# A change to a kernel

A Trainium2 kernel in raw Bass. Each change is traced through the code before it is run; then its result is given, and at the end why.

## The inputs

From the reference program:

~~~python
D_MODEL = 1024
BATCH = 1
SEQ = 256
DEPTH = 2
HEAD_DIM = 64
ATTN_SCALE = HEAD_DIM ** -0.5
SWA_HEADS = D_MODEL // 128
SWA_KV_HEADS = SWA_HEADS // 4
SWA_GROUP = SWA_HEADS // SWA_KV_HEADS
SWA_WINDOW = 128
SWA_BLOCK = 128
SC_WIDTH = D_MODEL // 2
SC_KSIZE = 3
MOBA_HEADS = D_MODEL // 128
MOBA_BLOCK = 256
MOBA_TOPK = 3
MOBA_QCHUNK = 32
N_ALIBI_HEADS = SWA_HEADS + MOBA_HEADS
FFN_HIDDEN = -(-8 * D_MODEL // (3 * 256)) * 256
ALPHA = (2 * DEPTH) ** 0.25
BETA = (8 * DEPTH) ** -0.25
LN_EPS = 1e-5
A_Q = SWA_HEADS * HEAD_DIM
A_KV = SWA_KV_HEADS * HEAD_DIM
C_QKV = MOBA_HEADS * HEAD_DIM
PROJ_SIZES = (A_Q, A_KV, A_KV,
              SC_WIDTH, SC_WIDTH, SC_WIDTH,
              C_QKV, C_QKV, C_QKV,
              D_MODEL, D_MODEL, D_MODEL)
PROJ_SPLITS = tuple(int(s) for s in np.cumsum(PROJ_SIZES)[:-1])
PROJ_WIDTH = int(sum(PROJ_SIZES))
CTX_LEN = 256
GRID_W = 64
EPS = 1e-6
HALF = 0.5
D_FF = 2816
N_ADA = 9
CONV_CH = 384
CONV_K = 31
N_HEADS = 8
def setup_inputs(seed=0):
    out = dict(first_inputs(seed))
    for name, value in second_inputs(seed + 1).items():
        if name != "x":
            out[name + "_2"] = value
    return out
def setup_inputs(seed=0):
    import zlib
    import numpy as np
    out = dict(_drawn_inputs(seed))
    spreads = {}
    factors = {'attn_sinks': 8.0,
     'ctx_2': 4.66,
     'g_ffn1_2': 8.0,
     'g_mix_2': 8.0,
     'b_dw_2': 32.433,
     'ln_g_conv_2': 46.503,
     'ln_b_conv_2': 51.507,
     'b_pw_conv_2': 32.049,
     'g_qnorm_2': 8.0,
     'w_uq_2': 2.749,
     'g_kvnorm_2': 8.0,
     'b_fourier_2': 31.445,
     'b_bgate_2': 24.105,
     'g_ffn2_2': 8.0,
     'g_final_2': 7.764}
    for name, (base, spread) in spreads.items():
        noise = np.random.default_rng([zlib.crc32(name.encode()), seed]).standard_normal(out[name].shape)
        drawn = base * np.exp(spread * noise) if base else spread * noise
        out[name] = jnp.asarray(drawn.astype(out[name].dtype))
    for name, factor in factors.items():
        out[name] = (out[name] * factor).astype(out[name].dtype)
    return out
~~~

## The kernel

This version passes the check below. Parts that the changes do not touch are left out, as marked.

~~~python
from contextlib import ExitStack
import numpy as np
import concourse.bass as bass
from concourse import mybir
ALU = mybir.AluOpType
ACT = mybir.ActivationFunctionType
F32 = mybir.dt.float32
F32R = mybir.dt.float32r
AX_X = mybir.AxisListType.X
P = 128
L = 2
D = 1024
DT = D // P
S = 256
QT = S // P
HD = 64
H = 8
FF = 2816
FT = FF // P
CHUNKS = [8, 8, FT - 16]
CHUNKS2 = [8, FT - 16, 8]
EARLY = 12
ALPHA = (2 * L) ** 0.25
# ... lines 24 to 31 left out
LN_EPS = 1e-5
EPS = 1e-6
SLOTS = 4
# ... lines 35 to 37 left out
CT = 3
# ... lines 39 to 41 left out
QK = HD + ROPE
QLT, KVT = 3, 2
# ... lines 44 to 56 left out
        self.sum, self.root, self.inverse, self.spread, self.tiles = sum_, root, inverse, spread, tiles
DOWN = Follow(1, 2, 1, 2, {2: [0], 3: [1, 2], 4: [3], 5: [4, 5], 6: [6], 7: [7]})
# ... lines 59 to 91 left out
        elif name in ("fdown102", "bout0", "fdown202"):
# ... lines 93 to 107 left out
        self.start, self.count, self.kt, self.offset = {}, {}, [], []
# ... lines 109 to 133 left out
class Tally:
    def __init__(self, eng, sem):
        self.eng, self.sem, self.n, self.per, self.it = eng, sem, 0, 0, 0
    def add(self, ins, k=1):
        ins.then_inc(self.sem, k)
        self.n += k
        return ins
    def wait(self, k=0):
        self.n += k
        self.eng.wait_ge(self.sem, self.n + self.per * self.it)
    def enter(self, it, per):
        self.it, self.per, self.at = it, per, self.n
    def leave(self, iters):
        assert self.n - self.at == self.per, (self.sem, self.n - self.at, self.per)
        self.n += self.per * (iters - 1)
        self.it = self.per = 0
# ... lines 150 to 193 left out
def program(nc, xT, ctxT, w_stream, w_ada, c_d, par1_d, par2_d, cst0_d, cst1_d, cst2_d, dft_d, out):
    plan = Plan()
    U = plan.start
    T2 = 2 * S
    with ExitStack() as ctx:
        def sem(name):
            return ctx.enter_context(nc.semaphore(name))
        def sb(where, name, shape, dt=F32):
            return where.enter_context(nc.sbuf_tensor(name, shape, dt))
# ... lines 203 to 213 left out
        tok = sb(ctx, "tok", [P, 2, 4])
        small = sb(ctx, "small", [P, 5, H * QT])
        smallc = sb(ctx, "smallc", [P, 3, H * QT])
        ident, ones = cst0[:, 0:P], cst0[:, P:2 * P]
# ... lines 218 to 242 left out
        lg = sb(one, "lg", [P, 2 * H, S])
# ... lines 244 to 250 left out
        x1, x1hi, x1lo = h[:, :, S:T2], uhi[:, :, S:T2], ulo[:, :, S:T2]
        y1hi, y1lo = yhi[:, 0:DT, S:T2], ylo[:, 0:DT, S:T2]
# ... lines 253 to 271 left out
        xsum = pt1[:, 1, 0:S]
        rs1, rs2, rs3 = pt1[:, 0, 0:S], pp[:, 3, :], spare[:, :]
        cdev = spare[:, :]
        banks = [ctx.enter_context(nc.psum_tensor(f"bank{b}", [P, 512], F32)) for b in range(SLOTS)]
        aux = ctx.enter_context(nc.psum_tensor("aux", [P, 4, 512], F32))
        banks += [aux[:, b, :] for b in range(4)]
        def p1(name, l, n):
            at, _ = PAR1[name]
            return par1[:, at + l * n:at + (l + 1) * n]
# ... lines 281 to 291 left out
        def in_group(i, first, n=GROUP):
# ... lines 293 to 297 left out
        s_used = sem("unit_used")
# ... lines 299 to 308 left out
        s_val = sem("dve_value_ready")
        s_dop = sem("dve_operand_ready")
        s_split = sem("act_split_ready")
        s_sread = sem("scores_read")
        s_prob = sem("probs_ready")
        s_outv = sem("out_ready")
        s_aval = sem("act_value_ready")
        s_mid = sem("first_block_out")
        s_ahi = sem("act_high_ready")
        s_sq = sem("squares_ready")
        s_nsq = sem("norm_squares_ready")
# ... lines 320 to 325 stand in the diff
        s_hhigh = sem("half_high_ready")
        s_hlow = sem("half_low_ready")
        s_stat = sem("sum_ready")
        s_mean = sem("token_value_ready")
        s_score = sem("scores_ready")
# ... lines 331 to 348 left out
        def after(u):
            return s_free[u % SLOTS], plan.freed(u) + 1
# ... lines 351 to 354 left out
        def _(sp):
# ... lines 356 to 380 left out
            for name, n in plan.count.items():
                per = 8 if name.startswith("bm") else SLOTS
                first = SLOTS if U[name] == 0 else 0
# ... lines 384 to 401 left out
        def _(pool):
            free = {"up00": ("merge0", 23), "up10": ("merge1", 23), "fup200": ("bout0c", 0)}
            seams = {"fup102": (0, 1), "fup200": (0, 1), "fup202": (0, 1), "fup112": (1, 0)}
            added, squared = Tally(pool, s_add), Tally(pool, s_hsq)
            def add_squares(s):
                cols = slice(s * S, (s + 1) * S)
                for m in range(DT):
                    if m > 1:
                        added.wait()
                    squared.wait(1)
                    if m:
                        ins = nc.gpsimd.tensor_tensor(big1[:, 0, cols], big1[:, 0, cols], big1[:, m, cols], ALU.add)
                        if m < DT - 1:
# ... lines 415 to 420 stand in the diff
                if name in free:
                    stage, j = free[name]
                    pool.wait_ge(*after(U[stage] + j))
                if name == "fup100":
                    pool.wait_ge(s_mid, DT)
                def load(r, i):
                    n = P * D
                    at = (first + r) * n
                    src = w_ada[at:at + n] if i is None else w_ada[bass.ds(per * n * i + at, n)]
                    to = ring(name)[r]
                    pool.dma_start(to, src.rearrange("(p a b) -> p a b", p=P,
                                                     a=to.shape[1])).then_inc(s_ada_land[r], 16)
                if first:
# ... lines 434 to 444 stand in the diff
        def _(act):
            val, stat, turned, head, applied = (Tally(act, s) for s in (s_val, s_stat, s_turned, s_head, s_applied))
            sc = nc.scalar
            def high(u, it=0, per=0):
                if u >= plan.units:
# ... lines 450 to 453 left out
                n = plan.kt[u] * P
                sc.copy(whi[:, u % SLOTS, 0:n], raw[:, u % SLOTS, 0:n]).then_inc(s_high, 1)
            def stream(u0, n, per, evac, tallies=(), then=None, ahead=False):
                iters = n // per
                if then is not None:
                    for j in range(n):
                        evac(j % per, j // per)
                        high(u0 + j + AHEAD)
                        then(j)
                    return
                def body(i):
                    for j in range(per):
                        if ahead:
                            high(u0 + j + AHEAD, i, per)
                        evac(j, i)
                        if not ahead:
                            high(u0 + j + AHEAD, i, per)
                repeat(act, iters - 1, body, tallies)
                for j in range(per):
                    if ahead:
                        high(u0 + n - per + j + AHEAD)
                    evac(j, iters - 1)
                    if not ahead:
                        high(u0 + n - per + j + AHEAD)
            def done(u0, j, i, per):
                act.wait_ge(s_used, u0 + j + per * i + 1)
            def bank(u0, j):
                return banks[(u0 + j) % SLOTS]
            def pair(u0, j):
                return banks[(u0 + j) % 2]
            def read(u0, j):
                return s_free[(u0 + j) % SLOTS]
# ... lines 486 to 492 left out
            def exp1(g, k):
# ... lines 494 to 497 left out
                for qt, cols in enumerate((slice(at, at + P), slice(at + P, at + TRI))):
                    sc.activation(logits[:, cols], logits[:, cols], ACT.Exp, bias=sm[:, 1, n + qt:n + qt + 1],
                                  scale=HD ** -0.5, accum_out=sm[:, 2, n + qt:n + qt + 1]).then_inc(s_aval, 1)
# ... lines 501 to 506 left out
            def high1(g, half):
                head.wait(1)
                j = 2 * (g % 2) + half
                sc.copy(y1((0, 8)[g // 2] + j)[0], banks[2 + half][:, 0:S]).then_inc(s_ahi, 1)
            def attend1(i):
# ... lines 512 to 516 left out
                if i == CONV_HIGH_AT:
                    val.wait(1)
                    sc.copy(y1hi[:, 4:8, :], bbb[:, 8:12, :]).then_inc(s_ahi, 1)
                for g, k in in_group(i, 5):
                    exp1(g, k)
            def hidden(name, c0, c1, sg, hid, ht, then=None, tile=0):
                u0 = U[name]
                sc.preload_act_table(ACT.Silu)
                def evac(j, i):
                    k = j // 2
                    if j % 2 == 0:
                        done(u0, j, i, 4)
                        sc.activation(sg(k)[:, c0:c1], bank(u0, j)[:, c0:c1], ACT.Silu).then_inc(read(u0, j), 1)
                    else:
                        act.wait_ge(*after_at(u0, j, i, 4))
                        sc.copy(ht[:, 2 * i + (tile + k), c0:c1], hid(k)[:, c0:c1]).then_inc(s_ahi, 1)
                stream(u0, plan.count[name], 4, evac, then=then, ahead=name[-1] != "0")
            def squares1(m):
                val.wait(1)
                sc.activation(lg[:, m:m + 2, :], x1[:, m:m + 2, :], ACT.Square).then_inc(s_nsq, 1)
# ... lines 537 to 547 stand in the diff
                    gm, bm = g[:, m:m + 1], b[:, m:m + 1]
                    sc.activation(x1hi[:, m, :], lg[:, m, :], ACT.Identity, bias=bm, scale=gm)
                    sc.activation(x1[:, m, :], lg[:, m, :], ACT.Identity, bias=bm, scale=gm).then_inc(s_ahi, 1)
            def half_square(s, m, u0=None):
                if u0 is not None:
                    act.wait_ge(*after(u0 + m))
                cols = slice(s * S, (s + 1) * S)
                ins = sc.activation(big1[:, m, cols], h[:, m, cols], ACT.Square)
                ins.then_inc(s_nsq if u0 is None else s_hsq, 1)
            def half_root(s, at):
                stat.wait(1)
                sc.activation(tok[:, 1, QT * s:QT * s + QT], aux[:, at:at + QT, 0], ACT.Sqrt, bias=rms_eps,
                              scale=1.0 / D).then_inc(s_aval, 1)
            def half_shift(l, which, s, m):
                applied.wait(1)
                cols = slice(s * S, (s + 1) * S)
                sc.activation(uhi[:, m, cols], big1[:, m, cols], ACT.Identity,
                              bias=mods(l, 3 * which)[:, m, s:s + 1]).then_inc(s_hhigh, 1)
            def to_second(j):
# ... lines 567 to 575 left out
                if j in (7, 8):
                    for m in range(4 * (j - 7), 4 * (j - 6)):
                        if m % 2 == 0:
                            val.wait(1)
                        sc.activation(h[:, m, S:T2], lg[:, m, :], ACT.Identity, bias=b[:, m:m + 1],
                                      scale=g[:, m:m + 1]).then_inc(s_mid, 1)
# ... lines 582 to 590 left out
            for l in range(L):
# ... lines 592 to 594 left out
                for j in range(18):
# ... lines 596 to 600 left out
                    elif j >= 14:
                        t, first = j % 2, j - j % 2
                        sc.copy(vc[:, t, (first - 14) * P:(first - 12) * P],
                                bank(u0, first)[:, t * S:(t + 1) * S]).then_inc(read(u0, first + 1 - t), 1)
                    else:
                        sc.copy(dst[j], bank(u0, j)[:, 0:S]).then_inc(read(u0, j), 1)
                u1 = U[f"bbb{l}"]
                if l == 0:
                    act.wait_ge(s_const, 6 * 16)
                    act.wait_ge(s_c, 16)
                    sc.activation(cs[:, :, :], cs[:, :, :], ACT.Silu).then_inc(s_aval, 1)
                sc.preload_act_table(ACT.Exp)
                for i in range(BESIDE_UNITS):
# ... lines 614 to 616 left out
                    sc.copy(to, pair(u1, i)[:, 0:S]).then_inc(read(u1, i), 1)
# ... lines 618 to 620 left out
                def gate_rows(i):
                    for br in range(3):
                        rows = gates[br][:, 4 * i:4 * i + 4, :]
                        sc.activation(rows, rows, ACT.Sigmoid).then_inc(s_gate, 1)
                gate_rows(0)
                def evac_m(j, i):
                    if j % 3 == 2:
                        val.wait(1)
                        sc.copy(x1hi[:, 4 * i + j // 3, :], lg[:, 3 + (j // 3) % 2, :]).then_inc(s_ahi, 1)
# ... lines 630 to 637 stand in the diff
                        half_root(0, 0)
                    hidden(f"up{l}{c}", 0, S, lambda k: lg[:, k, :], lambda k: lg[:, 2 + k, :], y1hi,
                           beside_shift(2) if l == L - 1 and c == 2 else None)
                    if l == L - 1 and c == 0:
                        def beside_squares(j):
                            for m in ((0, 1) if j == 0 else (j + 1,) if j < DT - 1 else ()):
                                half_square(0, m)
# ... lines 645 to 654 stand in the diff
            def update(u0, c0):
                def evac(j, i):
                    if 4 * i + j:
                        square(4 * i + j - 1, c0, u0)
                stream(u0, 8, 4, evac)
            def norm2(l, which, c0, ready):
                sc.preload_act_table(ACT.Sqrt)
                square(DT - 1, c0, ready)
                stat.wait(1)
                sc.activation(tok[:, 1, c0 // P:4], aux[:, c0 // P:4, 0], ACT.Sqrt, bias=rms_eps,
                              scale=1.0 / D).then_inc(s_aval, 1)
                if which is None:
                    return
                for m in range(DT):
                    val.wait(1)
                    for s in range(c0 // S, 2):
                        cols = slice(s * S, (s + 1) * S)
                        ins = sc.activation(uhi[:, m, cols], big1[:, m, cols], ACT.Identity,
                                            bias=mods(l, 3 * which)[:, m, s:s + 1])
# ... lines 674 to 677 left out
                def then(j):
                    if j == 0:
                        half_square(s, DT - 1, U[before])
                    if silu and j == f.root - 1:
                        sc.preload_act_table(ACT.Sqrt)
                    if j == f.root:
                        half_root(s, QT * s)
                        if silu:
                            sc.preload_act_table(ACT.Silu)
                    for m in f.tiles.get(j, ()):
                        half_shift(l, which, s, m)
                return then
            def seam(one_, other, s, l, which):
                sc.preload_act_table(ACT.Sqrt)
                stream(U[one_], 8, 4, lambda j, i: None, then=lambda j: half_square(s, j - 1, U[one_]) if j else None)
                first = follow(l, which, s, DOWN, one_)
                def then(j):
                    if j:
                        half_square(1 - s, j - 1, U[other])
                    first(j)
                stream(U[other], 8, 4, lambda j, i: None, then=then)
            def ffn2(l, f, which, before):
                up, down = f"fup{f}{l}", f"fdown{f}{l}"
# ... lines 701 to 715 left out
            def attention2(l):
# ... lines 717 to 719 left out
                def exp(n):
# ... lines 721 to 723 left out
                    sc.activation(pp[:, n % 2, 0:nk], banks[4 + n % 2][:, 0:nk], ACT.Exp, bias=small[:, 1, at:at + 1],
                                  scale=QK ** -0.5, accum_out=small[:, 2, at:at + 1]).then_inc(s_aval, 1)
# ... lines 726 to 772 left out
            for l in range(L):
# ... lines 774 to 858 left out
                def evac_g2(j, i):
                    if j % 2 == 0:
                        br, m = (1, 0)[j % 4 // 2], 2 * i + j // 4
                        done(u3, j, i, 8)
                        sc.activation(pp[:, j // 2, c0:T2], bank(u3, j)[:, c0:T2], ACT.Sigmoid,
                                      bias=bg[:, bass.ds(br * DT + m, 1)]).then_inc(read(u3, j), 1)
# ... lines 865 to 879 left out
        def _(dve):
            ve = nc.vector
            step = Tally(dve, s_dve)
            aval, ahi, mean, score, nsq, hhigh = (Tally(dve, s) for s in (s_aval, s_ahi, s_mean, s_score, s_nsq, s_hhigh))
# ... lines 884 to 890 left out
            def stream(u0, n, per, evac, tallies=(), then=None, ahead=False):
# ... lines 892 to 912 left out
            def done(u0, j, i, per):
                dve.wait_ge(s_used, u0 + j + per * i + 1)
            def bank(u0, j):
                return banks[(u0 + j) % SLOTS]
            def read(u0, j):
                return s_free[(u0 + j) % SLOTS]
            def rest(dst, src, hi):
                ve.tensor_tensor(dst, src, hi.bitcast(F32), ALU.subtract).then_inc(s_split, 1)
            def chained(ins):
# ... lines 922 to 927 stand in the diff
                ahi.wait(1)
                rest(x1lo[:, m, :], x1[:, m, :], x1hi[:, m, :])
            for u in range(2, AHEAD):
                low(u)
            def ada(name, j, i):
                first, per, loads, before = plan.ada[name]
                for o in range(2 * per):
                    if o * 4 // (2 * per) != j:
                        continue
# ... lines 937 to 941 left out
                    if not (isinstance(i, int) and first + o + i == 0):
                        dve.wait_ge(s_ada_sum, 2 * per * i + (2 * first + o))
                    out_ = waste2 if name[0] == "f" else waste1
                    ve.tensor_tensor_reduce(out_, ring(name)[r],
                                            cs[:, s, :].rearrange("p (a b) -> p a b", a=out_.shape[1]), 1.0, 0.0,
                                            ALU.mult, ALU.add, sums[:, o:o + 1]).then_inc(s_ada_sum, 1)
                if j == 3:
                    dve.wait_ge(s_ada_sum, 2 * per * i + 2 * (first + per))
                    ve.tensor_tensor(
# ... lines 951 to 953 left out
                        .to_broadcast([P, per, 2]), ALU.add).then_inc(s_ada_mod, 1)
# ... lines 955 to 1036 left out
            def hidden(name, c0, c1, sg, hid, hi, lo, then=None, tile=0):
                u0 = U[name]
                def evac(j, i):
                    k = j // 2
                    if j % 2:
                        dve.wait_ge(*after_at(u0, j - 1, i, 4))
                        done(u0, j, i, 4)
                        ve.tensor_tensor(hid(k)[:, c0:c1], sg(k)[:, c0:c1], bank(u0, j)[:, c0:c1],
                                         ALU.mult).then_inc(read(u0, j), 1)
                        ahi.wait(1)
                        t = 2 * i + (tile + k)
                        rest(lo[:, t, c0:c1], hid(k)[:, c0:c1], hi[:, t, c0:c1])
                    if name in plan.ada:
                        ada(name, j, i)
                stream(u0, plan.count[name], 4, evac, [(ahi, 2)], then, ahead=name[-1] != "0")
            def diagonal(dst, value, n):
                ve.tensor_tensor(dst.rearrange("p (t c) -> p t c", t=n), ident.unsqueeze(1).to_broadcast([P, n, P]),
                                 value.unsqueeze(2).to_broadcast([P, n, P]), ALU.mult).then_inc(s_dop, 1)
            def centre1():
                mean.wait(1)
                for m in range(0, DT, 2):
                    ve.scalar_tensor_tensor(x1[:, m:m + 2, :], banks[6][:, 0:S].unsqueeze(1).to_broadcast([P, 2, S]),
                                            -1.0 / D, x1[:, m:m + 2, :], ALU.mult, ALU.add).then_inc(s_val, 1)
            def variance1(m):
                if m == 0:
                    nsq.wait(1)
                    return
                nsq.wait(1)
                chained(ve.tensor_tensor(lg[:, 0:2, :], lg[:, 0:2, :], lg[:, m:m + 2, :], ALU.add))
                if m == DT - 2:
                    ve.tensor_tensor(lg[:, 0, :], lg[:, 0, :], lg[:, 1, :], ALU.add).then_inc(s_dop, 1)
            def inverse1():
                aval.wait(1)
                chained(ve.reciprocal(tok[:, 1, 0:QT], tok[:, 1, 0:QT]))
                diagonal(rs1, tok[:, 1, 0:QT], QT)
            def scaled1():
                mean.wait(1)
# ... lines 1074 to 1084 stand in the diff
                    rest(x1lo[:, m, :], x1[:, m, :], x1hi[:, m, :])
            def half_add(s, m):
                cols = slice(s * S, (s + 1) * S)
                if m > 1:
                    step.wait()
                nsq.wait(1)
                if m:
                    ins = ve.tensor_tensor(big1[:, 0, cols], big1[:, 0, cols], big1[:, m, cols], ALU.add)
                    if m < DT - 1:
                        step.add(ins)
                    else:
                        ins.then_inc(s_dop, 1)
# ... lines 1097 to 1101 left out
            def half_weight(l, which):
                w = 3 * which
                dve.wait_ge(s_ada_mod, plan.ada_iterations(DT * (NADA * l + w + 2)))
# ... lines 1105 to 1133 left out
                def then(j):
                    tiles = at.get(j, ())
                    if 0 in tiles:
                        mean.wait(1)
                    for m in tiles:
                        half_apply(which, s, m, rms)
                    while made:
                        half_low(l, which, s, made.pop(0))
                    made.extend(tiles)
                    if DT - 1 in tiles:
                        while made:
                            half_low(l, which, s, made.pop(0))
# ... lines 1146 to 1148 left out
                def then(j):
                    if j == f.inverse:
                        half_inverse(s)
                    tiles(j)
                return then
            def residual1(u0, first, last=True, then=None):
                def evac(j, i):
                    done(u0, j, i, 4)
                    m = 4 * i + j
                    if first:
                        ins = ve.scalar_tensor_tensor(x1[:, m, :], x1[:, m, :], ALPHA, bank(u0, j)[:, 0:S],
                                                      ALU.mult, ALU.add)
                    else:
                        ins = ve.tensor_tensor(x1[:, m, :], x1[:, m, :], bank(u0, j)[:, 0:S], ALU.add)
                    ins.then_inc(read(u0, j), 1)
                    if last and m:
                        dve.wait_ge(*after(u0 + m))
                        if m > 1:
                            step.wait()
                        ins = ve.tensor_tensor(xsum, x1[:, 0, :] if m == 1 else xsum, x1[:, m, :], ALU.add)
                        if m < DT - 1:
                            step.add(ins)
                        else:
                            ins.then_inc(s_dop, 1)
                stream(u0, 8, 4, evac, then=then)
# ... lines 1174 to 1186 left out
            for l in range(L):
# ... lines 1188 to 1197 left out
                def evac_m(j, i):
# ... lines 1199 to 1201 left out
                    done(u0, j, i, 12)
                    ve.tensor_tensor(lg[:, br, :], gates[br][:, m, :], bank(u0, j)[:, 0:S],
                                     ALU.mult).then_inc(read(u0, j), 1)
                    if br == 2:
                        dve.wait_ge(*after_at(u0, j, i, 12))
                        mg = lg[:, 3 + (j // 3) % 2, :]
                        chained(ve.tensor_tensor(lg[:, 0, :], lg[:, 0, :], lg[:, 1, :], ALU.add))
                        ve.tensor_tensor(mg, lg[:, 0, :], lg[:, 2, :], ALU.add).then_inc(s_val, 1)
# ... lines 1210 to 1228 stand in the diff
                    half_weight(l, which)
                aval.wait(1)
                t0 = c0 // P
                chained(ve.reciprocal(tok[:, 1, t0:4], tok[:, 1, t0:4]))
                diagonal(rs2[:, c0:T2], tok[:, 1, t0:4], 4 - t0)
                mean.wait(1)
                rms = banks[4][:, c0:T2]
                if which is None:
                    for m in range(DT):
                        ve.scalar_tensor_tensor(big1[:, m, c0:T2], h[:, m, c0:T2], p2("g_final", 0, DT)[:, m:m + 1],
                                                rms, ALU.mult, ALU.mult).then_inc(s_outv, 1)
                    return
                halves = [(s, slice(s * S, (s + 1) * S)) for s in range(c0 // S, 2)]
                for m in range(DT + 2):
                    if m < DT:
# ... lines 1244 to 1246 left out
                        ins.then_inc(s_val, 1)
                    if m >= 2:
# ... lines 1249 to 1253 left out
                        ins.then_inc(s_split, 1)
# ... lines 1255 to 1264 left out
            def update(name, c0, end, gate, c1=None, then=None):
                u0 = U[name]
                def evac(j, i):
                    done(u0, j, i, 4)
                    m = 4 * i + j
                    for s in range(c0 // S, end // S):
                        cols = slice(s * S, (s + 1) * S)
                        ins = ve.scalar_tensor_tensor(h[:, m, cols], bank(u0, j)[:, cols], gate(m, s), h[:, m, cols],
                                                      ALU.mult, ALU.add)
                    ins.then_inc(read(u0, j), 1)
                    if c1 is not None and m:
                        add_square(m - 1, c1)
                    if name in plan.ada:
                        ada(name, j, i)
# ... lines 1279 to 1289 left out
            def seam(one_, other, s, gate, l, which):
# ... lines 1291 to 1294 left out
                first = follow(l, which, s, DOWN)
                def then(j):
                    first(j)
# ... lines 1298 to 1402 left out
            for l in range(L):
# ... lines 1404 to 1484 left out
                by = {0: p2("b_pw", l, DT)}
                def evac_m2(j, i):
# ... lines 1487 to 1491 left out
                    bias = by[br][:, bass.ds(m, 1)] if br in by else 0.0
                    t = 2 * (j // 4)
                    ve.scalar_tensor_tensor(big2[:, t + j % 4 // 2, c0:T2], bank(u3, j)[:, c0:T2], bias,
                                            pp[:, j // 2, c0:T2], ALU.add, ALU.mult).then_inc(read(u3, j), 1)
                    if j % 4 == 3:
                        dve.wait_ge(*after_at(u3, j, i, 8))
                        chained(ve.tensor_tensor(big2[:, t, c0:T2], big2[:, t, c0:T2], big2[:, t + 1, c0:T2], ALU.add))
                        ve.tensor_tensor(big1[:, m, c0:T2], big1[:, m, c0:T2], big2[:, t, c0:T2],
                                         ALU.add).then_inc(s_val, 1)
# ... lines 1501 to 1509 left out
                else:
                    seam("bout0c", "bout0", 0, mix_gate(l), l, 2)
                    ffn2(l, "2", 2, True)
                    seam("fdown202c", "fdown202", 0, gate_of("2"), l + 1, 0)
            norm2(L - 1, None, S)
# ... lines 1515 to 1522 stand in the diff
                    pe.wait_ge(s_low, v + 1)
                    if plan.freed(v):
                        pe.wait_ge(s_free[v % SLOTS], plan.freed(v))
                def products(v, k):
                    w, s, out_ = slice(k * P, (k + 1) * P), v % SLOTS, banks[v % SLOTS][:, c0:c1]
                    te.matmul(out_, whi[:, s, w], hi(k)[:, c0:c1], start=k == 0, stop=False)
                    te.matmul(out_, whi[:, s, w], lo(k)[:, c0:c1], start=False, stop=False)
                    ins = te.matmul(out_, wlo[:, s, w], hi(k)[:, c0:c1], start=False, stop=k == n - 1)
# ... lines 1531 to 1533 left out
                for k in range(n - late):
                    from_.wait(1)
# ... lines 1536 to 1539 left out
                for k in range(max(n - late, 0), n):
                    from_.wait(1)
                    products(u, k)
                    products(u + 1, k)
            def by_token(src, t0, t1, from_=dop):
                from_.wait(1)
                for t in range(t0, t1):
                    ins = te.matmul(banks[4 + t][:, 0:1], src[:, t * P:(t + 1) * P], ones[:, 0:1],
                                    start=True, stop=True)
                ins.then_inc(s_stat, 1)
# ... lines 1550 to 1560 left out
            def spread(bank_, diagonal):
                dop.wait(1)
                te.matmul(bank_, ones, diagonal, start=True, stop=True).then_inc(s_mean, 1)
            def unit(u0, j, i, per, hi, lo, c0, c1, paired=False, fresh=False):
                u = u0 + j
                pe.wait_ge(s_low, u + 1 + per * i)
                if paired:
                    pe.wait_ge(*after(u - 2))
                elif plan.freed(u):
                    pe.wait_ge(s_free[u % SLOTS], plan.freed(u) + per // SLOTS * i)
                out_ = banks[u % (2 if paired else SLOTS)][:, c0:c1]
                for k in range(plan.kt[u]):
                    if fresh:
                        split.wait(1)
                    w = slice(k * P, (k + 1) * P)
                    te.matmul(out_, whi[:, u % SLOTS, w], hi(k)[:, c0:c1], start=k == 0, stop=False)
                    te.matmul(out_, whi[:, u % SLOTS, w], lo(k)[:, c0:c1], start=False, stop=False)
                    ins = te.matmul(out_, wlo[:, u % SLOTS, w], hi(k)[:, c0:c1], start=False,
                                    stop=k == plan.kt[u] - 1)
                ins.then_inc(s_used, 1)
            def units_v(u, n, hi, lo, tt):
# ... lines 1582 to 1586 left out
                for t in range(tt):
                    at = t * n * P
                    out_ = banks[(u + at // 512) % SLOTS][:, at % 512:at % 512 + n * P]
# ... lines 1590 to 1597 left out
            def stream(u0, n, per, hi, lo, c0, c1, ready=False, late=8, from_=split):
                iters = n // per
                first = 0
                if ready:
                    two_units(u0, lambda k: hi(0, k), lambda k: lo(0, k), c0, c1, late, from_)
                    for j in range(2, per):
                        unit(u0, j, 0, 0, lambda k: hi(j, k), lambda k: lo(j, k), c0, c1)
                    first = 1
                def body(i):
                    for j in range(per):
                        unit(u0 + first * per, j, i, per, lambda k: hi(j, k), lambda k: lo(j, k), c0, c1)
                repeat(pe, iters - first, body, [])
            tile = lambda t: (lambda j, k: t[:, k, :])
            x1h, x1l = tile(x1hi), tile(x1lo)
            def scores1(l, g, k):
# ... lines 1613 to 1616 left out
                half, j = (hh // 4, hh % 4) if kind == "a" else (hh % 2, hh // 2)
# ... lines 1618 to 1621 left out
                te.matmul(b[:, P:TRI], q[r, j, P:S], keys[r, :], start=True, stop=True).then_inc(s_score, 1)
            def turn1(g, k):
                prob.wait(1)
# ... lines 1625 to 1628 left out
            def outputs1(g, k):
                kind, _ = kind_of(g)
                hh = GROUP * (g % 2) + k
                pt.wait(1)
                if g and k % 2 == 0:
                    split.wait(2 if (g, k) == (3, 2) else 1)
                c, v = (hh // 4, va) if kind == "a" else (hh, vc)
                r = slice(HD * (hh % 2), HD * (hh % 2) + HD)
                b = banks[2 + k // 2]
                te.matmul(b[r, 0:S], v[:, 0, c * HD:(c + 1) * HD], pt1[:, k % 2, 0:S], start=True, stop=False)
                ins = te.matmul(b[r, P:S], v[:, 1, c * HD:(c + 1) * HD], pt1[:, k % 2, S:TRI],
                                start=False, stop=True)
                if hh % 2:
                    ins.then_inc(s_head, 1)
            def attend1(l, i):
                for g, k in in_group(i, 0):
                    scores1(l, g, k)
                for g, k in in_group(i, 10):
# ... lines 1647 to 1655 stand in the diff
                hi_, lo_ = (lambda k: x1hi[:, k, :]), (lambda k: x1lo[:, k, :])
                two_units(u0, hi_, lo_, 0, S)
                for j in range(2, 18):
                    if j == 5:
                        units_v(u0 + j, 1, hi_, lo_, QT)
                    elif j >= 14:
                        if j % 2 == 0:
                            units_v(u0 + j, 2, hi_, lo_, QT)
                    else:
                        unit(u0, j, 0, 0, hi_, lo_, 0, S)
                for i in range(BESIDE_UNITS):
                    unit(U[f"bbb{l}"], i, 0, 0, hi_, lo_, 0, S, True)
                    if i == 0:
                        pe.wait_ge(*after(U[f"qkv{l}"] + 13))
                        pe.wait_ge(s_const, 6 * 16)
                    if i == 8:
                        pe.wait_ge(*after(U[f"qkv{l}"] + 17))
                    attend1(l, i)
                split.wait(2)
                for i in (-2, -1):
# ... lines 1676 to 1692 stand in the diff
                    sq.wait(1)
                    ins = te.matmul(bank_[:, c0:T2], ones, src(m)[:, c0:T2], start=m == 0, stop=m == n - 1)
                ins.then_inc(s_stat, 1)
            def follow(s, f):
                def then(j):
                    if j == f.sum:
                        by_token(big1[:, 0, :], QT * s, QT * (s + 1), hsum)
# ... lines 1700 to 1715 stand in the diff
            y2h, y2l = tile(yhi), tile(ylo)
            def ffn2(l, f, split_):
                up, down, c0 = f"fup{f}{l}", f"fdown{f}{l}", 0 if split_ else S
                n = 2 * CHUNKS2[0]
                if l == 0 and f == "1":
                    hlow.wait(DT)
                    each("fup100c", u2h, u2l, 0, S, to_second)
                    for j in range(8):
                        unit(U["fdown100c"], j, 0, 0, lambda k: yhi[:, k, :], lambda k: ylo[:, k, :], 0, S,
                             fresh=j == 0)
                    stream(U["fup100"], n, 4, u2h, u2l, S, T2, ready=True, from_=hlow)
                    stream(U["fdown100"], 8, 4, y2h, y2l, S, T2, ready=True, late=1)
                elif split_:
                    each(up + "0c", u2h, u2l, 0, S, follow(1, UP), hlow)
                    stream(U[up + "0l"], EARLY, 4, u2h, u2l, S, T2, ready=True, from_=hlow)
                    split.wait(EARLY // 2)
# ... lines 1732 to 1928 left out
    c0 = np.zeros((P, NCST0), np.float32)
# ... lines 1930 to 1937 left out
    c1 = np.concatenate([x for y in (da, dc) for x in (y[:, 0, 0:P], y[:, 1, :])], 1).astype(np.float32)
# ... lines 1939 to 1948 left out
    tok = np.stack([np.cos(b), -np.sin(b)], 1) / np.sqrt(S)
    tok = tok.reshape(QT, P, 2, S).transpose(1, 0, 2, 3).reshape(P, -1)
# ... lines 1951 to 1962 left out
    c0, c1, c2, dft = constants()
# ... lines 1964 to 1980 left out
~~~

## The check

Each version is built for the chip and then run in the instruction-level simulator with its race detector on. The run must end, and the outputs must be finite and agree with the reference within bounds. A version can fail by a data race, a semaphore race, a deadlock, NaN or inf, wrong values, a read of memory that it has not written, or a refusal by the build. The simulator fills memory that was never written with NaN and refuses most reads of bytes that still belong to an earlier tile. The race detector takes semaphore waits and drains, with what follows from them, as order. Queue order serves between TensorE's matmuls and transposes, except in the row-tile case below; on another engine it does not order a compute instruction's write after an earlier compute instruction's read, whatever the distance. It also counts as data races, when nothing orders them, two engines on one PSUM bank and 32-partition quadrant, reads included; two matmuls from different row tiles of one tiling mode into one bank and quadrant; and two Pool instructions in which different Q7 cores both read or both write the same 16 partitions, the cores being counted from each operand's start partition. A wait on an engine's compute instruction covers its earlier compute instructions. Most reads of SBUF or PSUM bytes last written under another tensor's name are refused, padding included.

## Change 1, to the kernel above

~~~diff
--- before.py
+++ after.py
@@ -320,6 +320,8 @@
         s_hsq = sem("half_squares_ready")
         s_add = sem("half_squares_added")
         s_hsum = sem("half_squares_summed")
+        s_lastsq = sem("last_square_ready")
+        s_first = sem("first_moments_ready")
         s_aop = sem("act_operand_ready")
         s_pt = sem("turned_probs_ready")
         s_applied = sem("half_applied")
@@ -415,6 +417,18 @@
                             added.add(ins)
                         else:
                             ins.then_inc(s_hsum, 1)
+            def add_squares1():
+                squared.wait(2)
+                added.add(nc.gpsimd.tensor_tensor(lg[:, 0:2, :], lg[:, 0:2, :], lg[:, 2:4, :], ALU.add))
+                for m in (1, 4, 5, 6):
+                    if m > 1:
+                        squared.wait(1)
+                    added.wait()
+                    ins = nc.gpsimd.tensor_tensor(lg[:, 0, :], lg[:, 0, :], lg[:, m, :], ALU.add)
+                    if m < 6:
+                        added.add(ins)
+                    else:
+                        ins.then_inc(s_hsum, 1)
             pool.wait_ge(s_used, SLOTS)
             pool.dma_start(cs[:, :, :], c_d.rearrange("p (s d) -> p s d", s=2)).then_inc(s_c, 16)
             for name, (first, per, _, _) in plan.ada.items():
@@ -434,11 +448,15 @@
                     pool.wait_ge(s_ada_sum, 2 * first)
                 for r in range(per):
                     load(r, None)
+                if name in ("up00", "up10"):
+                    add_squares1()
                 if plan.count[name] > SLOTS:
                     with pool.Fori(1, plan.count[name] // SLOTS) as i:
                         for r in range(per):
                             pool.wait_ge(s_ada_sum, 2 * per * i + 2 * (first + r + 1 - per))
                             load(r, i)
+                if name == "up02":
+                    add_squares1()
                 for s in seams.get(name, ()):
                     add_squares(s)
         @block.scalar
@@ -537,11 +555,27 @@
             def root1():
                 stat.wait(1)
                 sc.activation(tok[:, 1, 0:QT], aux[:, 0:QT, 0], ACT.Sqrt, bias=ln_eps, scale=1.0 / D).then_inc(s_aval, 1)
-            def norm1(g, b):
+            def beside_norm1(u0):
+                def then(j):
+                    if j == 4:
+                        for m in (0, 2):
+                            val.wait(1)
+                            sc.activation(lg[:, m:m + 2, :], x1[:, m:m + 2, :], ACT.Square).then_inc(s_hsq, 1)
+                        val.wait(1)
+                    if j > 4:
+                        act.wait_ge(*after(u0 + j))
+                    if j >= 4:
+                        sc.activation(lg[:, j, :], x1[:, j, :], ACT.Square).then_inc(s_hsq if j < 7 else s_lastsq, 1)
+                return then
+            def norm1(name, g, b):
                 sc.preload_act_table(ACT.Sqrt)
-                for m in range(0, DT, 2):
-                    squares1(m)
-                root1()
+                stream(U[name], 8, 4, lambda j, i: None, then=beside_norm1(U[name]))
+                val.wait(1)
+                stat.wait(1)
+                for t in range(QT):
+                    ins = sc.activation(tok[:, 1, t:t + 1], aux[:, t:t + 1, 0], ACT.Sqrt, bias=tok[:, 0, QT + t:QT + t + 1],
+                                        scale=1.0 / D)
+                ins.then_inc(s_aval, 1)
                 for m in range(DT):
                     if m % 2 == 0:
                         val.wait(1)
@@ -630,8 +664,7 @@
                     if j == 5 and isinstance(i, int) and i == 0:
                         gate_rows(1)
                 stream(U[f"merge{l}"], 24, 12, evac_m, [(val, 4)], ahead=True)
-                stream(U[f"out{l}"], 8, 4, lambda j, i: None)
-                norm1(p1("ln1_g", l, DT), p1("ln1_b", l, DT))
+                norm1(f"out{l}", p1("ln1_g", l, DT), p1("ln1_b", l, DT))
                 for c, n in enumerate(CHUNKS):
                     if l == L - 1 and c == 1:
                         sc.preload_act_table(ACT.Sqrt)
@@ -645,10 +678,10 @@
                         stream(U[f"down{l}{c}"], 8, 4, lambda j, i: None, then=beside_squares)
                     elif l == L - 1 and c == 1:
                         stream(U[f"down{l}{c}"], 8, 4, lambda j, i: None, then=beside_shift(1))
+                    elif l < L - 1 and c == len(CHUNKS) - 1:
+                        norm1(f"down{l}{c}", p1("ln2_g", l, DT), p1("ln2_b", l, DT))
                     else:
                         stream(U[f"down{l}{c}"], 8, 4, lambda j, i: None)
-                if l < L - 1:
-                    norm1(p1("ln2_g", l, DT), p1("ln2_b", l, DT))
             def square(m, c0, u0):
                 act.wait_ge(*after(u0 + m))
                 sc.activation(big1[:, m, c0:T2], h[:, m, c0:T2], ACT.Square).then_inc(s_nsq, 1)
@@ -922,6 +955,7 @@
                 step.add(ins)
                 step.wait()
             nothing = lambda j, i: None
+            norms = Tally(dve, s_first)
             low(0)
             low(1)
             for m in range(DT):
@@ -1074,11 +1108,56 @@
                 for m in range(0, DT, 2):
                     ve.tensor_tensor(lg[:, m:m + 2, :], x1[:, m:m + 2, :],
                                      banks[7][:, 0:S].unsqueeze(1).to_broadcast([P, 2, S]), ALU.mult).then_inc(s_val, 1)
-            def norm1():
-                centre1()
-                for m in range(0, DT, 2):
-                    variance1(m)
+            def centre(m, n, by):
+                wide = banks[6][:, 0:S].unsqueeze(1).to_broadcast([P, n, S])
+                return ve.scalar_tensor_tensor(x1[:, m:m + n, :], wide, by, x1[:, m:m + n, :], ALU.mult, ALU.add)
+            def norm1(name, first):
+                u0 = U[name]
+                half = -1.0 / (D // 2)
+                def evac(r, i):
+                    j = 4 * i + r
+                    done(u0, j, 0, 0)
+                    if j > 4:
+                        step.wait()
+                    if first:
+                        ins = ve.scalar_tensor_tensor(x1[:, j, :], x1[:, j, :], ALPHA, bank(u0, j)[:, 0:S],
+                                                      ALU.mult, ALU.add)
+                    else:
+                        ins = ve.tensor_tensor(x1[:, j, :], x1[:, j, :], bank(u0, j)[:, 0:S], ALU.add)
+                    ins.then_inc(read(u0, j), 1)
+                    if j in (1, 2, 3, 5, 6):
+                        dve.wait_ge(*after(u0 + j))
+                        if j in (2, 3, 6):
+                            step.wait()
+                        ins = ve.tensor_tensor(xsum, x1[:, j - 1, :] if j in (1, 5) else xsum, x1[:, j, :], ALU.add)
+                        if j in (3, 6):
+                            ins.then_inc(s_dop, 1)
+                        else:
+                            step.add(ins)
+                def then(j):
+                    if j == 4:
+                        mean.wait(1)
+                        dve.wait_ge(*after(u0 + 4))
+                        centre(0, 2, half).then_inc(s_val, 1)
+                        centre(2, 2, half).then_inc(s_val, 1)
+                        centre(4, 1, half).then_inc(s_val, 1)
+                        step.add(centre(5, 1, half / ALPHA if first else half))
+                    if j == 5:
+                        step.add(centre(6, 2, half / ALPHA if first else half))
+                stream(u0, 8, 4, evac, then=then)
+                dve.wait_ge(s_first, norms.n + 1)
+                norms.n += 1
+                a, b = tok[:, 0, 0:QT], tok[:, 0, QT:2 * QT]
+                chained(ve.tensor_scalar(a, banks[7][:, 0:QT], 1.0 / D, None, ALU.mult))
+                chained(ve.scalar_tensor_tensor(b, a, -1.0, a, ALU.mult, ALU.mult))
+                ve.tensor_scalar(b, b, LN_EPS, None, ALU.add).then_inc(s_val, 1)
+                mean.wait(1)
+                step.add(centre(0, 2, -1.0 / D))
+                step.add(centre(2, 2, -1.0 / D))
                 inverse1()
+                step.add(centre(4, 2, -1.0 / D))
+                step.add(centre(6, 2, -1.0 / D))
+                step.wait()
                 scaled1()
                 for m in range(DT):
                     ahi.wait(1)
@@ -1210,19 +1289,19 @@
                         ahi.wait(1)
                         rest(x1lo[:, m, :], mg, x1hi[:, m, :])
                 stream(u0, 24, 12, evac_m, [(ahi, 4), (step, 4)], ahead=True)
-                residual1(U[f"out{l}"], True)
-                norm1()
+                norm1(f"out{l}", True)
                 for c, n in enumerate(CHUNKS):
                     if l == L - 1 and c == 1:
                         half_inverse(0)
                     hidden(f"up{l}{c}", 0, S, lambda k: lg[:, k, :], lambda k: lg[:, 2 + k, :], y1hi, y1lo,
                            beside_apply(2) if l == L - 1 and c == 2 else None)
+                    if l < L - 1 and c == len(CHUNKS) - 1:
+                        norm1(f"down{l}{c}", False)
+                        continue
                     residual1(U[f"down{l}{c}"], c == 0, c == len(CHUNKS) - 1,
                               (beside_squares, beside_apply(1), None)[c] if l == L - 1 else None)
                     if l == L - 1 and c == 1:
                         half_low(0, 0, 0, 3)
-                if l < L - 1:
-                    norm1()
             def norm2(l, which, c0):
                 add_square(DT - 1, c0)
                 if which is not None:
@@ -1515,8 +1594,8 @@
         @block.tensor
         def _(pe):
             te = nc.tensor
-            split, sq, dop, aop, prob, pt, hlow, hsum = (
-                Tally(pe, s) for s in (s_split, s_sq, s_dop, s_aop, s_prob, s_pt, s_hlow, s_hsum))
+            split, sq, dop, aop, prob, pt, hlow, hsum, lastsq = (
+                Tally(pe, s) for s in (s_split, s_sq, s_dop, s_aop, s_prob, s_pt, s_hlow, s_hsum, s_lastsq))
             def two_units(u, hi, lo, c0, c1, late=8, from_=split):
                 n = plan.kt[u]
                 def start(v):
@@ -1647,9 +1726,34 @@
                     turn1(g, k)
                 for g, k in in_group(i, 11):
                     outputs1(g, k)
-            def norm1():
-                spread(banks[6][:, 0:S], xsum)
-                by_token(lg[:, 0, :], 0, QT)
+            def each(name, hi, lo, c0, c1, then, from_=None, late=8):
+                u0, first = U[name], 0
+                if from_ is not None:
+                    two_units(u0, lambda k: hi(0, k), lambda k: lo(0, k), c0, c1, late, from_)
+                    first = 2
+                    then(0)
+                    then(1)
+                for j in range(first, plan.count[name]):
+                    unit(u0, j, 0, 0, lambda k: hi(j, k), lambda k: lo(j, k), c0, c1)
+                    then(j)
+            def norm1(name, hi, lo):
+                each(name, hi, lo, 0, S, lambda j: spread(banks[6][:, 0:S], xsum) if j == 4 else None, split, 1)
+                dop.wait(1)
+                pe.wait_ge(*after(U[name] + 7))
+                for t in range(QT):
+                    rows, out_ = slice(t * P, (t + 1) * P), banks[7][:, t:t + 1]
+                    te.matmul(out_, xsum[:, rows], ones[:, 0:1], start=True, stop=False)
+                    ins = te.matmul(out_, x1[:, 7, rows], ones[:, 0:1], start=False, stop=True)
+                ins.then_inc(s_first, 1)
+                te.matmul(banks[6][:, 0:S], ones, xsum, start=True, stop=False)
+                te.matmul(banks[6][:, 0:S], ones, x1[:, 7, :], start=False, stop=True).then_inc(s_mean, 1)
+                hsum.wait(1)
+                lastsq.wait(1)
+                for t in range(QT):
+                    rows, out_ = slice(t * P, (t + 1) * P), banks[4 + t][:, 0:1]
+                    te.matmul(out_, lg[:, 0, rows], ones[:, 0:1], start=True, stop=False)
+                    ins = te.matmul(out_, lg[:, 7, rows], ones[:, 0:1], start=False, stop=True)
+                ins.then_inc(s_stat, 1)
                 spread(banks[7][:, 0:S], rs1)
             for l in range(L):
                 u0 = U[f"qkv{l}"]
@@ -1676,17 +1780,17 @@
                     pe.wait_ge(*after(U[f"merge{l}"] + i))
                 stream(U[f"merge{l}"], 24, 12, lambda j, k: y1(4 * (j % 3) + k)[0],
                        lambda j, k: y1(4 * (j % 3) + k)[1], 0, S)
-                stream(U[f"out{l}"], 8, 4, x1h, x1l, 0, S, ready=True, late=1)
-                norm1()
+                norm1(f"out{l}", x1h, x1l)
                 for c, n in enumerate(CHUNKS):
                     stream(U[f"up{l}{c}"], 2 * n, 4, x1h, x1l, 0, S, ready=c == 0)
                     if l == L - 1 and c == 1:
                         spread(banks[4][:, 0:S], rs2[:, 0:S])
+                    if l < L - 1 and c == len(CHUNKS) - 1:
+                        norm1(f"down{l}{c}", tile(y1hi), tile(y1lo))
+                        continue
                     stream(U[f"down{l}{c}"], 8, 4, tile(y1hi), tile(y1lo), 0, S, ready=True, late=1)
                     if l == L - 1 and c == 0:
                         by_token(big1[:, 0, :], 0, QT)
-                if l < L - 1:
-                    norm1()
             u2h, u2l = tile(uhi), tile(ulo)
             def add_up(bank_, n, c0, src):
                 for m in range(n):
@@ -1700,16 +1804,6 @@
                     if j == f.spread:
                         spread(banks[4 + QT * s][:, s * S:(s + 1) * S], rs2[:, s * S:(s + 1) * S])
                 return then
-            def each(name, hi, lo, c0, c1, then, from_=None, late=8):
-                u0, first = U[name], 0
-                if from_ is not None:
-                    two_units(u0, lambda k: hi(0, k), lambda k: lo(0, k), c0, c1, late, from_)
-                    first = 2
-                    then(0)
-                    then(1)
-                for j in range(first, plan.count[name]):
-                    unit(u0, j, 0, 0, lambda k: hi(j, k), lambda k: lo(j, k), c0, c1)
-                    then(j)
             def seam(one_, other, s, hi, lo, late):
                 each(one_, hi, lo, s * S, (s + 1) * S, lambda j: None, split, late)
                 each(other, hi, lo, (1 - s) * S, (2 - s) * S, follow(s, DOWN))
~~~

### Trace

1. The hunks in order.
   - Semaphores `s_lastsq` and `s_first` are new.
   - Pool gains `add_squares1` on `lg` (s_hsq, s_add, s_hsum). It is called under `up00` and `up10` before the loop, and under `up02` after it.
   - ACT's norm1 now squares beside the `out`/`down` stream and takes the root with bias `tok[:,0,2+t]`.
   - DVE's norm1 centres in two passes over x1, with bank 6, bank 7 and tok row 0.
   - PE's norm1 uses `each`, with banks 4 to 7. `each` moves up.
   - The calls to the old norm1 and `residual1` for these units are replaced.

2. Arithmetic. At j=3 xsum is the sum of tiles 0..3. Bank 6 gets its sum over partitions, and `half = -1/512` is right for 4*128 values. Tiles 0..4 already hold the residual, so they take `half`. Tiles 5..7 are centred before `x1*ALPHA + bank`, so they take `half/ALPHA`. For down02, `first` is False and plain `half` fits. After this, tiles 0..3 sum to zero, so x1[4]+x1[5]+x1[6] plus x1[7] is the whole sum. DVE forms a = sum/D and b = -a*a + LN_EPS, and the root takes sumsq/D + b, which is the variance plus eps. The last centring uses -1/D of the total. The values agree.

3. Semaphore counts for one norm.
   - s_val: DVE raises it at centre(0,2), centre(2,2) and centre(4,1), once for b, and four times in `scaled1`, 8 in all. ACT waits 2+1, then 1, then 4, also 8.
   - s_dop: j=3, j=6 and the diagonal make 3. PE waits in spread, `dop.wait(1)` and spread, 3.
   - s_mean: three from PE. DVE waits in then(4), after b, and in `scaled1`.
   - s_hsq: two pairs and tiles 4, 5, 6 make 5. Pool waits 2+1+1+1.
   - s_hsum, s_lastsq, s_first, s_stat and s_aval: one each, with one wait each.
   - s_nsq: the squares and `variance1` both drop out, so it stays level.

4. Is Pool called as often as the norms run? Norms run for out0, down02 and out1. Calls are at `up00`, `up02` and `up10`, in that order if the plan lists them so. Whether `up02` is in `plan.ada` stands in left-out lines; the count of `up` chunk 2 is 12, and the `fup…2` names serve as keys in the same way. At `up00` the static loads are issued, then Pool waits for squares that precede up00's units, so its loop is needed only later. At `up02` the loop ends on sums made inside hidden(up02), before down02. No cycle appears.

5. Pool's chain: lg0:2 += lg2:4, then `added.wait()`, lg0 += lg1, then tiles 4, 5, 6, each after `added.wait()` and, from 4 on, `squared.wait(1)`. Each core works on its own 16 partitions of every operand. All operands are SBUF. PE reads lg[0] only after hsum and lg[7] after lastsq.

6. DVE's own hazards. For j=1..3, `after(u0+j)` precedes the xsum add, and j=2,3 also wait on step. then(4) waits on mean, which follows PE's dop wait and so covers the xsum add's reads, and on after(u0+4), which covers x1[4]. evac(5) begins with `step.wait()`, which covers centre(5,1) and, before it, centre(4,1), so xsum = x1[4]+x1[5] reads finished data. centre(6,2) is in step, and evac(6) and evac(7) wait for it. xsum is overwritten at j=5 after mean, so PE's first read is over.

7. Could the three engines block? PE's unit 4 needs the bank freed by evac(0) and s_low(u0+4). `low` and `high` run AHEAD units in front, and AHEAD is at least 3 by `range(2, AHEAD)`. DVE at then(4) waits for the spread after unit 4. ACT at then(4) waits for DVE's three s_val. ACT at j=5..7 waits for evac j, which needs only PE units whose halves precede it. After the stream, ACT waits for b, DVE for s_first, and PE for the j=6 xsum and after(7). Then PE waits for Pool and for ACT's square 7, issued before ACT's wait on b. No cycle.

8. Suspicion: do `step.add(centre(0, 2, -1.0 / D))` and `step.add(centre(2, 2, -1.0 / D))` overwrite x1[0:4] while ACT still squares it? Those centres wait only for mean, and PE has not yet waited for hsum. But ACT's then(4) precedes `high(u0 + 5 + AHEAD)` on its queue, and the later `low` on DVE subtracts that high part. The wait in `low` is left out, but it must read whi. A wait on that high covers ACT's earlier squares, tiles 0..6 by the end of the stream. Tiles 4..7 are centred after `inverse1`, whose aval follows stat, hence hsum and lastsq. Closed for both groups.

9. Own-engine reads before the final centring: the j=6 add read x1[6], and its dop is behind PE's s_first. x1[7]'s evac is behind `pe.wait_ge(*after(U[name] + 7))`. PE's read of x1[7] precedes s_mean. The four centres are followed by `step.wait()` before `scaled1`. Clean.

10. PSUM. Bank 6 is rewritten after the j=6 dop, behind every DVE read of it at then(4) and then(5). In bank 7, the t=1 `start=True` clears bits but not data, as the Trainium skill's PSUM page states, and group t=0 is complete, so column 0 survives. DVE reads columns 0:2 after s_first. PE writes rs1's spread there only after the diagonal's dop, which DVE issues later. Banks 4 and 5 are read by ACT after stat. No two engines share a bank unordered. ScalarE and VectorE reads of PSUM are legal.

11. `lg` reuse. ACT writes lg[0:8] after s_val from DVE, behind merge's reads. Its own earlier copies of lg[3] and lg[4] were awaited by DVE's `ahi.wait(1)`. `scaled1` overwrites lg after aval, so after PE's and Pool's reads. x1 is rewritten by ACT after s_val.

12. tok row 0: a and b are written with `chained` between them, and b is read by ACT after val. The next norm's write follows the aval that covers ACT's bias read. Other users of row 0 are not printed. Shapes [P,1] and [P,1,S] match. `each` is handed (j,k) functions, and its split waits equal the old `ready=True, late=1`.

13. Weighing: every count balances. The riskiest new access is the final centring of x1[0:4] against ACT's squares, closed by the high/low handshake in the stream. What remains is the unseen plan entry for `up02` and unseen uses of tok row 0. The forecast is a pass.

Verdict before the run: it passes the check (chance of passing: 81 in 100).

### Result

The version passed the check. It also gave the right result on a Trainium2 chip.

## Why change 1 passed

A near version failed with a data race:

~~~text
PsumBankConflict: PSUM bank conflict (core 0): DVE READ(bank2) and the earlier PE WRITE(bank2) both use PSUM bank 2, partitions 0-31, and nothing orders them: the earlier instruction is PE instruction #1840 and engine DVE is only synchronized with PE instructions through #1816.
Prior Instruction I-17123 :  PE Matmult out=[dt.float32@bank2_set:[[512, 128], [1, 256]]] in=[dt.float32r@uhi_set+3840:[[4096, 128], [1, 256]], dt.float32r@wlo_set+2944:[[4096, 128], [1, 128]]] start_tensor_calc=False stop_tensor_calc=True tile_size=(128, 128) tile_position=(0, 0)  update:S[unit_used]++1
[cut]
~~~

From that version to this one:

~~~diff
--- before.py
+++ after.py
@@ -1115,5 +1115,6 @@
                 u0 = U[name]
                 half = -1.0 / (D // 2)
-                def evac(j, i):
+                def evac(r, i):
+                    j = 4 * i + r
                     done(u0, j, 0, 0)
                     if j > 4:
@@ -1137,4 +1138,5 @@
                     if j == 4:
                         mean.wait(1)
+                        dve.wait_ge(*after(u0 + 4))
                         centre(0, 2, half).then_inc(s_val, 1)
                         centre(2, 2, half).then_inc(s_val, 1)
~~~

The easiest place to break was the index in DVE's `evac`. ACT's printed `stream` calls `evac(j % per, j // per)` when `then` is given. DVE's counterpart is left out, but the edit implies the same form. With `per` 4, the first argument runs 0..3 twice. `j = 4 * i + r` restores 0..7, so `done(u0, j, 0, 0)` waits for `s_used` to reach u0+j+1.

The near version took the first argument as `j`. On the fifth call it would wait only for u0+1, already met, and read the bank that PE was filling with unit u0+4, since banks repeat every 4 units. The message fits: DVE reads bank2 while PE's last matmul of a unit (`update:S[unit_used]++1`) writes it. DVE is synchronized through #1816, and #1840 is 24 later: 8 k tiles times 3 matmuls, one whole unit. The unit is likely u0+4.

The rule comes from the check and the message: two engines on one PSUM bank and quadrant need an order. The Trainium skill's PSUM page calls such a collision a hardware error.

`dve.wait_ge(*after(u0 + 4))` differs too. It puts tile 4's residual write before `centre(4, 1, half)`, which DVE queue order alone would not; the near run stopped on the PSUM pair and does not test it.

The trace in hindsight. The forecast was right, but the trace never asked what arguments `stream` passes; step 6 simply took `evac(5)` as tile 5, the very point on which the near version failed. Its wait on `after(u0+4)` was named correctly.

Step 7 is false in "AHEAD is at least 3 by `range(2, AHEAD)`": that range is legal and empty for 2, so the line proves no such bound.

The counts in step 3 hold: 8 for `s_val`, 3 for `s_dop`, 3 for `s_mean`, 5 for `s_hsq`.

Step 4 guessed the `up02` plan entry, step 8 leaned on the left-out wait in `low` and on DVE's left-out stream, and step 12 left other uses of tok row 0 open. The pass shows no fault there in the simulator.

To carry over. When a per-unit callback is rewritten to wait on and branch by an absolute unit number, check which arguments its stream helper passes: a remainder modulo the slot count makes the completion wait refer to an earlier unit in the same PSUM bank.
